# A change to a kernel

A Trainium2 kernel in Tile. Each change is traced through the code before it is run; then its result is given, and at the end why.

## The inputs

From the reference program:

~~~python
D_MODEL = 1024
BATCH = 1
SEQ = 256
DEPTH = 2
HEAD_DIM = 64
N_RET_HEADS = 6
N_ATTN_HEADS = 6
N_GMLP_GROUPS = 4
GMLP_GROUP_DIM = 64
RET_WIDTH = N_RET_HEADS * HEAD_DIM
ATTN_WIDTH = N_ATTN_HEADS * HEAD_DIM
GMLP_WIDTH = N_GMLP_GROUPS * GMLP_GROUP_DIM
MIX_WIDTH = RET_WIDTH + ATTN_WIDTH + GMLP_WIDTH
IN_PROJ_WIDTH = 4 * RET_WIDTH + 3 * ATTN_WIDTH + 2 * GMLP_WIDTH
RET_CHUNK = 128
GMLP_CHUNK = 128
DILATED_PATTERNS = ((128, 1), (512, 4), (2048, 16))
ROPE_THETA = 10000.0
FFN_HIDDEN = ((8 * D_MODEL + 3 * 256 - 1) // (3 * 256)) * 256
EPS = 1e-6
DEPTH_2 = 1
GRID_W = 64
CTX_LEN = 256
SSD_EXPAND = 2
D_INNER = SSD_EXPAND * D_MODEL
SSD_HEADDIM = 64
SSD_HEADS = D_INNER // SSD_HEADDIM
SSD_GROUPS = 4
SSD_STATE = 128
SSD_CONV = 5
SSD_CHUNK = 128
D_BC = SSD_GROUPS * SSD_STATE
D_XBC = D_INNER + 2 * D_BC
POOL_WINDOWS = (2, 4, 8, 16)
POOL_WIDTH = D_MODEL
POOL_GROUPS = len(POOL_WINDOWS)
POOL_GROUP_DIM = POOL_WIDTH // POOL_GROUPS
MOE_GROUPS = 4
def setup_inputs(seed=0):
    out = dict(first_inputs(seed))
    for name, value in second_inputs(seed + 1).items():
        if name != "x":
            out[name + "_2"] = value
    return out
def setup_inputs(seed=0):
    import zlib
    import numpy as np
    out = dict(_drawn_inputs(seed))
    spreads = {}
    factors = {'ctx_2': 8.0,
     'c_ctx_2': 8.0,
     'b_gate_2': 6.802,
     'conv_b_2': 57.187,
     'd_skip_2': 64.0,
     'ssd_norm_g_2': 5.235,
     'ln2_b_2': 2.971,
     'b_router_group_2': 20.561,
     'b_router_expert_2': 8.0}
    for name, (base, spread) in spreads.items():
        noise = np.random.default_rng([zlib.crc32(name.encode()), seed]).standard_normal(out[name].shape)
        drawn = base * np.exp(spread * noise) if base else spread * noise
        out[name] = __import__('jax').numpy.asarray(drawn.astype(out[name].dtype))
    for name, factor in factors.items():
        out[name] = (out[name] * factor).astype(out[name].dtype)
    return out
~~~

## The kernel

This version passes the check below. Parts that the changes do not touch are left out, as marked.

~~~python
import math
from contextlib import ExitStack
import numpy as np
import concourse.bass as bass
import concourse.tile as tile
from concourse import mybir
F32 = mybir.dt.float32
F32R = mybir.dt.float32r
I32 = mybir.dt.int32
AF = mybir.ActivationFunctionType
OP = mybir.AluOpType
AX = mybir.AxisListType
PSUM = bass.MemoryType.PSUM
P = 128
S = 256
D = 1024
DEPTH = 2
NH = 6
HD = 64
FFN = 2816
NJ = FFN // P
EPS1 = 1e-6
EPS2 = 1e-5
ALPHA = 2.0 ** 0.25
NE = 32
CAP = 64
RING = 5
NSPL = 4
NA4 = 18
NA2 = 5
# ... lines 31 to 37 stand in the diff
YS = (1.5, 2.0, 1.5, 1.0, 1.5, 1.5, 1.5, 1.5, 1.5, 1.5)
VBB_AT = (2, 3, 5, 7)
# ... lines 40 to 45 stand in the diff
V_GFFN = 16
V_BS = 32
V_CW = 40
V_CB = 160
V_BG = 184
V_PS = 200
V_NG = 208
V_C = 224
V_LG = 240
V_LB = 248
V_N = 256
C_UF = 0
C_UB = 128
C_SF = 256
C_SB = 384
C_INV = 512
C_ID = 544
C_IO64 = 672
C_IO8 = 736
C_N = 744
R_DTB = 0
R_ALOG = 64
R_DSK = 128
R_BR = 160
R_N = 196
def consts():
    p = np.arange(P)
    c = np.zeros((P, C_N), np.float32)
    c[:, C_ID:C_ID + P] = np.eye(P)
    c[:, C_UF:C_UF + P] = p[:, None] <= p[None, :]
    c[:, C_UB:C_UB + P] = p[:, None] >= p[None, :]
    c[:, C_SF:C_SF + P] = p[:, None] > p[None, :]
    c[:, C_SB:C_SB + P] = p[:, None] < p[None, :]
    t = np.arange(S)[:, None]
    s = np.arange(S)[None, :]
# ... lines 81 to 166 left out
Z_ORDER = ("aq", "ak", "gg", "av", "rq", "rk", "rv", "rg")
# ... lines 168 to 170 left out
        self.gen, self.due, self.after, self.done = gen, 0.0, None, False
class Pair:
    def __init__(self, hi, lo):
        self.hi, self.lo = hi, lo
    def h(self, k):
        return self.hi[k // 4][:, k % 4, :]
    def l(self, k):
        return self.lo[k // 4][:, k % 4, :]
    def two(self, k):
        a = k % 4
        return self.hi[k // 4][:, a:a + 2, :], self.lo[k // 4][:, a:a + 2, :]
class Emit:
    def __init__(self, ctx, tc, A, out):
# ... lines 184 to 201 left out
        self.hip = ec(tc.tile_pool(name="hip", bufs=NSPL))
        self.lop = ec(tc.tile_pool(name="lop", bufs=NSPL))
# ... lines 204 to 226 left out
    def spawn(self, gen):
        t = Task(gen)
        self.tasks.append(t)
        self.step(t)
        return t
# ... lines 232 to 250 left out
    def join(self, t):
        while not t.done:
            due = [x for x in self.tasks if x.after is None or x.after.done]
            x = min(due, key=lambda x: x.due)
            self.clk = max(self.clk, x.due)
            self.step(x)
# ... lines 257 to 262 left out
    def tr(self, out, src, ident=None):
# ... lines 264 to 270 left out
    def start_plan(self, plan):
        self.plan = plan
        self.start_experts()
        self.il = self.live = self.isp = self.half_i = self.nsp = 0
        self.iu = 0
        self.ready_halves, self.pending_lo = [], []
        self.loaded = {}
        self.pump_loads()
    def pump_loads(self):
        while self.il < len(self.plan) and self.live < RING:
            kind, key, src, n = self.plan[self.il]
            raw = self.rawp.tile([P, 2048], F32, tag="raw", name=f"raw_{self.il}")
            self.nc.sync.dma_start(raw[:, :n], src)
            self.loaded[self.il] = raw
            self.il += 1
            self.live += 1
        while self.il == len(self.plan) and self.live < RING and RING_A <= self.rr < RING_A + RING:
            self.prefetch()
            self.live += 1
    def pump(self):
        self.pump_loads()
        while self.pending_lo:
            lo, src, hi, eng = self.pending_lo.pop(0)
            eng.tensor_tensor(lo, src, hi.bitcast(F32), op=OP.subtract)
        while self.nsp < NSPL:
            while self.isp < len(self.plan) and self.plan[self.isp][0] == "raw":
                self.isp += 1
            if self.isp >= len(self.plan) or self.isp not in self.loaded:
                break
            kind, key, src, n = self.plan[self.isp]
            raw = self.loaded[self.isp]
            h = n // 2
            self.n += 1
            hi = self.hip.tile([P, 1024], F32R, tag="hi", name=f"hi_{self.n}")[:, :h]
            lo = self.lop.tile([P, 1024], F32R, tag="lo", name=f"lo_{self.n}")[:, :h]
            s = raw[:, self.half_i * h:(self.half_i + 1) * h]
            if key[0] == "vo":
                sv = s.rearrange("p (k n) -> p k n", n=512)
# ... lines 309 to 315 stand in the diff
            if self.half_i == 2:
                self.half_i = 0
                del self.loaded[self.isp]
                self.isp += 1
                self.live -= 1
                self.pump_loads()
    def half(self, key, i):
        self.pump()
        if any(p[2] is self.ready_halves[0][2] for p in self.pending_lo):
            self.pump()
        k, j, hi, lo = self.ready_halves.pop(0)
        assert (k, j) == (key, i), (k, j, key, i)
        return hi, lo
    def done(self, n=1):
        self.nsp -= n
    def raw(self, key):
        while self.plan[self.iu][1] != key:
            assert self.plan[self.iu][0] != "raw", (self.plan[self.iu][1], key)
            self.iu += 1
        if self.iu not in self.loaded:
            self.pump_loads()
        t = self.loaded.pop(self.iu)
        self.iu += 1
        return t
    def raw_done(self):
        self.live -= 1
        self.pump_loads()
    def ps(self, pool):
        self.n += 1
        return pool.tile([P, 512], F32, tag=pool.name, name=f"{pool.name}{self.n}_{self.ph}")
    def pA(self):
        return self.ps(self.pa)
    def pB(self):
        return self.ps(self.pb)
    def pT(self):
        return self.ps(self.pt)
    def a4(self, name, dt=F32):
        self.n += 1
        return self.ar.tile([P, 1024], dt, tag="a4", name=f"{name}_{self.n}")
    def b4(self, name):
        self.n += 1
        return self.ar2.tile([P, 1024], F32, tag="b4", name=f"{name}_{self.n}")
    def m(self, n=512, dt=F32):
        self.n += 1
        return self.mp.tile([P, 512], dt, tag="m", name=f"m_{self.n}")[:, :n]
    def small(self, a, b=None):
        self.n += 1
        v = self.smp.tile([P, 16], F32, tag="sm", name=f"sm_{self.n}")[:, :a * (b or 1)]
        return v if b is None else v.rearrange("p (a b) -> p a b", b=b)
    def quarter(self, name, dt=F32R):
        return self.a4(name, dt).rearrange("p (k s) -> p k s", k=4)
    def pair(self, name):
        return Pair([self.quarter(name + "h"), self.quarter(name + "h")],
                    [self.quarter(name + "l"), self.quarter(name + "l")])
    def split(self, src, hi, lo):
        self.nc.scalar.activation(hi, src, AF.Copy)
        self.nc.vector.tensor_tensor(lo, src, hi.bitcast(F32), op=OP.subtract)
# ... lines 373 to 383 stand in the diff
        return [[self.x[t][:, n * 512:(n + 1) * 512] for n in range(2)] for t in range(2)]
    def natural(self, X, ps, key, n, kh, first, last):
        for i in range(2):
            hi, lo = self.half(key, i)
            for t in range(2):
                sl = slice(t * P, (t + 1) * P)
                for k in range(2):
                    kk = 4 * kh + 2 * i + k
                    c = slice(k * n, (k + 1) * n)
                    self.mm3(ps[t], X.h(kk)[:, sl], X.l(kk)[:, sl], hi[:, c], lo[:, c],
                             first and i == 0 and k == 0, last and i == 1 and k == 1)
            self.done()
    def natural_last(self, X, ps, key, n, kh):
        w = [self.half(key, i) for i in range(2)]
        for t in range(2):
            sl = slice(t * P, (t + 1) * P)
            for k in range(4):
                hi, lo = w[k // 2]
                c = slice((k % 2) * n, (k % 2 + 1) * n)
                self.mm3(ps[t], X.h(4 * kh + k)[:, sl], X.l(4 * kh + k)[:, sl], hi[:, c], lo[:, c], False, k == 3)
        self.done(2)
    def columns(self, ps, key, i, xs):
        hi, lo = self.half(key, i)
        n = len(xs)
        for k, (xh, xl) in enumerate(xs):
            c = slice(k * P, (k + 1) * P)
            self.mm3(ps, hi[:, c], lo[:, c], xh, xl, k == 0, k == n - 1)
        self.done()
    def transposes(self, src, k0):
        ps = self.pT()
        for k in range(2):
            for t in range(2):
                self.tr(ps[:, k * 256 + t * P:k * 256 + (t + 1) * P], src[t][:, (k0 + k) * P:(k0 + k + 1) * P])
        return ps.rearrange("p (k s) -> p k s", k=2)
    def scaled_split(self, ps, X, o, g):
# ... lines 419 to 423 left out
    def transpose_scaled(self, src, X, gcol, k0=0, k1=8, dst0=None):
# ... lines 425 to 429 left out
    def make_plan(self):
        A = self.A
        p = []
        def w(key, src, n=2048):
            p.append(("w", key, src, n))
        def r(key, src, n=2048):
            p.append(("raw", key, src, n))
        def ada(i):
            r(("ada", i), A["vada"][i // 8, i % 8])
        def fill(i):
            for f in FILLS[i]:
                w(("cx", f), A["vx"][f])
        def down(l, jj):
            w(("wdn", l, jj), A["wdn"][l, jj])
        for l in range(DEPTH):
            u = 0
            for nm in Z_ORDER:
                for kh in range(2):
                    if nm == "gg":
                        w(("z", l, nm, kh), A["wzb"][l, kh])
                    else:
                        w(("z", l, nm, kh), A["wza"][l, Z_INDEX[nm], kh], 1536)
# ... lines 452 to 470 left out
        for k, u in MIX_ORDER:
# ... lines 472 to 475 left out
            else:
                w(("vb" if u >= 8 else "vx", u), A["vx"][u])
# ... lines 478 to 492 left out
        return p
    def rope_tables(self):
        nc, per = self.nc, self.pr
        pf = self.small(2)
        nc.vector.tensor_copy(pf, self.pos)
        def t2():
            return self.m(64).rearrange("p (t i) -> p t i", t=2)
        ang, nf, w = t2(), t2(), t2()
        for t in range(2):
            nc.vector.tensor_scalar(ang[:, t, :], self.cst[:, C_INV:C_INV + 32], pf[:, t:t + 1], None, op0=OP.mult)
        ni = per.tile([P, 2, 32], I32, name="ni")
        nc.vector.tensor_scalar(nf, ang, 1.0 / (2.0 * math.pi), None, op0=OP.mult)
        nc.vector.tensor_copy(ni, nf)
        nc.vector.tensor_copy(nf, ni)
        c1 = 6.28125
        c2 = math.floor((2 * math.pi - c1) * 2 ** 21) / 2 ** 21
        c3 = 2 * math.pi - c1 - c2
        yield 0.5
        for c in (c1, c2, c3):
            nc.vector.scalar_tensor_tensor(ang, nf, -c, ang, op0=OP.mult, op1=OP.add)
        yield 0.5
        lim = 3.1415925
        self.cs = per.tile([P, 2, 2, 2, 32], F32, name="cos_sin")
        self.csr = per.tile([P, 2, 2, 2, 32], F32, name="cos_sin_r")
        for off, i in ((math.pi / 2, 0), (0.0, 1)):
            v = t2()
            nc.vector.tensor_scalar(v, ang, off, None, op0=OP.add)
            for s in (1.0, -1.0):
                nc.vector.tensor_scalar(w, v, s * math.pi, -s * 2.0 * math.pi,
                                        op0=OP.is_gt if s > 0 else OP.is_lt, op1=OP.mult)
                nc.vector.tensor_tensor(v, v, w, op=OP.add)
                yield 0.2
            nc.vector.tensor_scalar(v, v, -lim, lim, op0=OP.max, op1=OP.min)
            yield 0.5
            for j in range(2):
# ... lines 528 to 534 stand in the diff
            sl = slice(n * 512, (n + 1) * 512)
            for t in range(2):
                o = self.m()
                nc.vector.scalar_tensor_tensor(o, ps[t][n], s1[:, t:t + 1], g[:, sl], op0=OP.mult, op1=OP.mult)
                (nc.gpsimd, nc.vector)[t].tensor_tensor(self.x[t][:, sl], self.x[t][:, sl], o, op=OP.add)
            yield YP[1]
    def gain_row(self, row):
        g = self.a4("gain")
        self.nc.gpsimd.dma_start(g, self.A["rows"][row:row + 1, :].partition_broadcast(P))
# ... lines 544 to 550 stand in the diff
        for t in range(2):
            nc.vector.tensor_scalar(xn[t], self.x[t], s1[:, t:t + 1], None, op0=OP.mult)
        yield YP[3]
        yield from self.transpose_scaled(xn, hx, V_GFFN + 8 * l)
# ... lines 555 to 566 stand in the diff
    def rope(self, ps, dst):
        nc = self.nc
        rot = [self.m(384), self.m(384)]
        for t in range(2):
            tmp = self.m(384)
            pv, rv, tv = (a.rearrange("p (h e i) -> p h e i", h=NH, e=2) for a in (ps[t], rot[t], tmp))
            nc.vector.tensor_tensor(rv, pv, self.csr[:, t, 0][:, None].to_broadcast([P, NH, 2, 32]), op=OP.mult)
            for e in range(2):
                nc.vector.tensor_tensor(tv[:, :, e, :], pv[:, :, 1 - e, :],
                                        self.csr[:, t, 1, e][:, None, :].to_broadcast([P, NH, 32]), op=OP.mult)
            nc.gpsimd.tensor_tensor(rot[t], rot[t], tmp, op=OP.add)
        yield 4.0
        for p0, np_ in ((0, 2), (2, 1)):
            pt = self.pT()
            for p in range(np_):
                for t in range(2):
                    self.tr(pt[:, p * 256 + t * P:p * 256 + (t + 1) * P], rot[t][:, (p0 + p) * P:(p0 + p + 1) * P])
            nc.scalar.activation(dst[:, p0:p0 + np_, :], pt[:, :np_ * 256].rearrange("p (a s) -> p a s", a=np_), AF.Copy)
            yield 0.8
    def group_norm(self, dst, src, t, ng, wait, first=0.0):
        nc = self.nc
        if first:
            yield first
        m, r = self.small(t, ng), self.small(t, ng)
        sv = self.m(t * ng * 64).rearrange("p (t g d) -> p t g d", t=t, g=ng)
        nc.vector.tensor_reduce(m, src, axis=AX.X, op=OP.add)
        nc.vector.tensor_scalar(m, m, 1.0 / 64.0, None, op0=OP.mult)
        nc.vector.tensor_tensor(src, src, m[:, :, :, None].to_broadcast([P, t, ng, 64]), op=OP.subtract)
        nc.scalar.activation(sv, src, AF.Square)
        yield wait[0]
        nc.vector.tensor_reduce(r, sv, axis=AX.X, op=OP.add)
        self.rstd(r.rearrange("p t g -> p (t g)"), r.rearrange("p t g -> p (t g)"), 1.0 / 64.0, EPS1, t * ng)
        yield wait[1]
        nc.vector.tensor_tensor(dst, src, r[:, :, :, None].to_broadcast([P, t, ng, 64]), op=OP.mult)
    def weigh(self, py, j, sT, v, h):
# ... lines 602 to 607 left out
    def retention(self, qT, kT, vv, tv, ry):
        nc = self.nc
        def scores(p):
# ... lines 611 to 616 left out
            for i in range(2):
# ... lines 618 to 623 left out
                cur.append((sT, h))
# ... lines 625 to 628 left out
        py = None
        for p in range(3):
# ... lines 631 to 637 left out
            if p > 0:
                h0, nh = (0, 4) if p == 1 else (4, 2)
                for t in range(2):
                    nc.scalar.activation(ry[:, t, h0:h0 + nh, :], py[:, t, 0:nh, :], AF.Copy)
                rn = ry[:, :, h0:h0 + nh, :]
                self.trn.append(self.spawn(self.group_norm(rn, rn, 2, nh, (1.0, 1.5), 1.0)))
    def attention(self, qT, kT, v, tv, Y):
        nc = self.nc
        mx, den = self.small(2, NH), self.small(2, NH)
        def scores(p):
# ... lines 648 to 653 left out
            for i in range(2):
# ... lines 655 to 661 left out
                cur.append((s, h))
# ... lines 663 to 680 left out
        py = None
        for p in range(3):
# ... lines 683 to 692 left out
            for s, h in cur:
                pts.append((turn(s), h))
# ... lines 695 to 698 left out
            if p > 0:
                h0, nh = (0, 4) if p == 1 else (4, 2)
                for t in range(2):
                    nc.vector.tensor_tensor(Y[t][:, Y_ATT + h0 * 64:Y_ATT + (h0 + nh) * 64].rearrange("p (h d) -> p h d", h=nh),
                                            py[:, t, 0:nh, :], den[:, t, h0:h0 + nh, None].to_broadcast([P, nh, 64]), op=OP.mult)
            yield 0.5
    def gmlp(self, l, ps, Y):
# ... lines 706 to 709 left out
        for t in range(2):
            nc.scalar.activation(gv[:, t].rearrange("p g d -> p (g d)"), ps[t][:, 256:512], AF.Gelu_apprx_tanh,
                                 scale=self.rs[:, t:t + 1])
            nc.scalar.activation(u[:, t, :], ps[t][:, 0:256], AF.Gelu_apprx_tanh, scale=self.rs[:, t:t + 1])
        yield 1.5
        yield from self.group_norm(vg.rearrange("p g t d -> p t g d"), gv, 2, 4, (3.0, 4.0))
# ... lines 716 to 718 left out
            self.mm(pm[:, g * 128:(g + 1) * 128], self.wsT[:, (l * 4 + g) * P:(l * 4 + g + 1) * P],
                    vg[:, g].rearrange("p t d -> p (t d)"))
        yield 0.5
        for g in range(4):
            c = V_BS + l * 4 + g
            for t in range(2):
                nc.vector.scalar_tensor_tensor(Y[t][:, Y_GM + g * 64:Y_GM + (g + 1) * 64],
                                               pm[:, g * 128 + t * 64:g * 128 + (t + 1) * 64],
                                               self.vec[:, c:c + 1], u[:, t, g * 64:(g + 1) * 64],
                                               op0=OP.add, op1=OP.mult)
    def layer(self, l):
        nc = self.nc
        self.ph = "z%d" % l
        hx = self.hx
        Y = [self.a4("Y"), self.a4("Y")]
        g = self.gain_row(l)
        qk, tq, vv = {}, {}, {}
        u = 0
        yx = Pair([], [])
        def y_front():
            yield ta
            yield tg
            yx.hi.append(self.quarter("yh"))
            yx.lo.append(self.quarter("yl"))
            for k0 in (0, 2):
                ps = self.transposes(Y, k0)
                self.split(ps, *yx.two(k0))
                yield 0.5
        def y_back():
            yield tr
            yx.hi.append(self.quarter("yh"))
            yx.lo.append(self.quarter("yl"))
            for k0, h0, h1 in ((4, 0, 4), (6, 4, 6)):
                yield self.trn[h0 // 4]
                for t in range(2):
# ... lines 754 to 760 stand in the diff
        for nm in Z_ORDER:
            n = 512 if nm == "gg" else 384
            ps = [self.pA()[:, :n], self.pA()[:, :n]]
            for kh in range(2):
                self.natural(hx, ps, ("z", l, nm, kh), n, kh, kh == 0, kh == 1)
# ... lines 766 to 771 stand in the diff
            elif nm[1] == "v":
                vv[nm] = self.a4(nm)[:, :768].rearrange("p (t d) -> p t d", t=2)
                for t in range(2):
                    nc.scalar.activation(vv[nm][:, t, :], ps[t], AF.Copy, scale=self.rs[:, t:t + 1])
            elif nm == "gg":
                tg = self.spawn(self.gmlp(l, ps, Y))
            else:
                srg, th = [self.m(384), self.m(384)], [self.m(384), self.m(384)]
                for t in range(2):
                    nc.scalar.activation(th[t], ps[t], AF.Tanh, scale=self.rsh[:, t:t + 1])
                    nc.scalar.activation(srg[t], ps[t], AF.Copy, scale=self.rsh[:, t:t + 1])
                for t in range(2):
                    nc.vector.scalar_tensor_tensor(srg[t], th[t], 1.0, srg[t], op0=OP.add, op1=OP.mult)
            if nm == "av":
                def att():
                    yield tq["ak"]
                    yield from self.attention(qk["aq"], qk["ak"], vv["av"], tq["ak"], Y)
                ta = self.spawn(att())
            if nm == "rk":
                ry = self.a4("ry")[:, :768].rearrange("p (t h d) -> p t h d", t=2, h=NH)
                trv = Task(None)
                self.trn = []
                def ret():
                    yield tq["rk"]
                    yield ta
                    yield from self.retention(qk["rq"], qk["rk"], vv, trv, ry)
                tr = self.spawn(ret())
            if nm == "rv":
                trv.done = True
                tf = self.spawn(y_front())
        self.ph = "wo%d" % l
        self.cxs = self.cxs if l else None
        tc = self.spawn(self.ctx_prep()) if l == 0 else None
        self.join(tf)
        tb = self.spawn(y_back())
# ... lines 807 to 815 left out
        self.join(tb)
        self.natural(yx, [po[0][0], po[1][0]], ("wo", l, 0, 1), 512, 1, False, True)
        self.natural_last(yx, [po[0][1], po[1][1]], ("wo", l, 1, 1), 512, 1)
        if tc is not None:
            self.join(tc)
# ... lines 821 to 823 left out
        def chain():
            yield from self.post_add(po, g)
            yield from self.ffn_norm(l, hx)
        t = self.spawn(chain())
        self.fill(2 * l)
        self.join(t)
        self.hold = False
        pf = [[self.pA() for _ in range(2)] for _ in range(2)]
        def down(jj, last=False):
            key = ("wdn", l, jj)
            if last:
                w = [self.half(key, kt) for kt in range(2)]
            for a in range(2):
                if not last:
                    w = {a: self.half(key, a)}
# ... lines 839 to 848 left out
                self.done(2)
        fs = {}
        g = self.gain_row(2 + l)
        xs = [(hx.h(k), hx.l(k)) for k in range(8)]
        for j in range(NJ):
            pg, pu = self.pB()[:, :256], self.pB()[:, :256]
            self.columns(pg, ("wgu", l, j), 0, xs)
            f = self.m()
            nc.scalar.activation(f[:, 0:256], pg, AF.Tanh, scale=0.5)
            nc.vector.scalar_tensor_tensor(f[:, 0:256], f[:, 0:256], 1.0, pg, op0=OP.add, op1=OP.mult)
            self.columns(pu, ("wgu", l, j), 1, xs)
            nc.vector.scalar_tensor_tensor(f[:, 256:512], f[:, 0:256], 0.5, pu, op0=OP.mult, op1=OP.mult)
            fr = self.m(dt=F32R)
            self.split(f[:, 256:512], fr[:, 0:256], fr[:, 256:512])
            fs[j] = (fr[:, 0:256], fr[:, 256:512])
            if j % 2 == 1 and j < 16:
                self.ada_step()
            if j % 2 == 0 and 2 <= j:
                down(j // 2 - 1)
        down(NJ // 2 - 1, True)
        return pf, g
    def start(self):
        nc, A = self.nc, self.A
        self.hx = self.pair("h")
        self.ada_start()
        self.join(self.spawn(self.transpose_scaled(self.x, self.hx, V_GMIX)))
        self.pump()
        self.pump()
        self.masks = [self.b4("dm"), self.b4("dm")]
        self.dmask = lambda h: self.masks[h // 4][:, (h % 4) * 256:(h % 4 + 1) * 256]
        self.ab = self.masks[1][:, 512:896]
        self.wsT = self.b4("wsT")
        nc.scalar.dma_start(self.cst[:, C_UF:C_INV], A["cst"][:, C_UF:C_INV])
        nc.scalar.dma_start(self.wsT, A["wsT"])
        nc.scalar.dma_start(self.masks[1][:, :896], A["dmask"][:, 1024:1920])
        nc.scalar.dma_start(self.masks[0], A["dmask"][:, 0:1024])
        nc.scalar.dma_start(self.rsm, A["rsm"].partition_broadcast(P))
# ... lines 886 to 892 stand in the diff
            nc.gpsimd.tensor_tensor(wv, wv, self.cst[:, C_UF:C_UF + P][:, None, :].to_broadcast([P, 8, P]), op=OP.mult)
        self.spawn(rest())
    def first_block(self):
        for l in range(DEPTH):
            pf, g = self.layer(l)
            self.hx = self.pair("h")
            def chain():
                yield from self.post_add(pf, g)
                if l + 1 < DEPTH:
                    yield from self.z_norm(l + 1, self.hx)
                else:
                    yield from self.mix_input(self.hx)
            self.hold = True
            t = self.spawn(chain())
            self.fill(2 * l + 1)
            self.join(t)
            self.hold = False
    def ada_start(self):
        nc, A, per = self.nc, self.A, self.pr
        self.modT = per.tile([P, 2, 4, 4], F32, name="modT")
        self.csil = per.tile([P, 8, 32], F32, name="csil")
        nc.gpsimd.memset(self.csil, 0.0)
        th = self.small(8)
        for i in range(2):
            c = self.vec[:, V_C + 8 * i:V_C + 8 * i + 8]
            nc.scalar.activation(th, c, AF.Tanh, scale=0.5)
            nc.vector.scalar_tensor_tensor(self.csil[:, :, i], th, 1.0, c, op0=OP.add, op1=OP.mult)
        nc.vector.tensor_scalar(self.csil, self.csil, 0.5, None, op0=OP.mult)
        self.ada_i = 0
        self.ada_row(0)
    def ada_row(self, r):
        self.modrow = self.m()
        self.nc.vector.memset(self.modrow, 0.0)
        for j in range(4):
            self.nc.scalar.dma_start(self.modrow[32 * j:32 * j + 2], self.A["bada"][j, :, r])
    def ada_step(self):
        nc = self.nc
        r, k = divmod(self.ada_i, 8)
        raw = self.raw(("ada", self.ada_i))
        ps = self.pT()
# ... lines 933 to 935 left out
        nc.vector.tensor_tensor(self.modrow, self.modrow, ps, op=OP.add)
        self.ada_i += 1
        if k == 7:
            if r == 0:
                self.spawn(self.mod_columns(self.modrow))
# ... lines 941 to 948 left out
        src = self.md_dram[r:r + 1, j // 512:j // 512 + 2, :].rearrange("a j n -> a (j n)")
# ... lines 950 to 960 left out
    def dt_raw(self, xs, key):
        ps = self.pB()[:64, :S]
        for i in range(2):
            hi, lo = self.half(key, i)
            for k in range(4):
                c = slice(k * 64, (k + 1) * 64)
                self.mm3(ps, hi[:, c], lo[:, c], *xs[4 * i + k], i == 0 and k == 0, i == 1 and k == 3)
# ... lines 968 to 975 left out
        ps = self.pT()
# ... lines 977 to 998 left out
        self.nc.scalar.activation(b[:, 0:256], ps, AF.Copy)
        self.nc.scalar.activation(b[:, 256:512], b[:, 0:256], AF.Identity, scale=self.vec[:, V_CW + ct * 5 + 2:V_CW + ct * 5 + 3],
                                  bias=self.vec[:, V_CB + ct:V_CB + ct + 1])
        return b
    def conv_rest(self, b, ct, dst=None, wait=YC):
        nc = self.nc
        u, acc = b[:, 0:256], b[:, 256:512]
        for k in (0, 1, 3, 4):
            d = k - 2
            o0, o1 = max(0, -d), S - max(0, d)
            w = self.vec[:, V_CW + ct * 5 + k:V_CW + ct * 5 + k + 1]
            nc.vector.scalar_tensor_tensor(acc[:, o0:o1], u[:, o0 + d:o1 + d], w, acc[:, o0:o1], op0=OP.mult, op1=OP.add)
        yield wait[0]
        nc.scalar.activation(u, acc, AF.Tanh)
        yield wait[1]
        nc.vector.scalar_tensor_tensor(acc if dst is None else dst, u, 1.0, acc, op0=OP.add, op1=OP.mult)
        yield wait[2]
        return acc
    def halve_conv(self):
        v = self.vec[:, V_CW:V_PS]
        self.nc.vector.tensor_scalar(v, v, 0.5, None, op0=OP.mult)
    def fill(self, i):
        ph, self.ph = self.ph, "cx"
        for f in FILLS[i]:
            self.ctx_unit(f)
        self.ph = ph
    def ctx_prep(self):
        nc = self.nc
        nc.sync.dma_start(self.sg_dram.rearrange("b r q t -> (b r) (q t)"), self.A["cseg"])
        raw = self.raw("ctxT")
        rv = raw.rearrange("p (k s) -> p k s", k=8)
        mT = self.modT[:, 1].rearrange("p j t -> p (j t)")
        X = self.pair("c")
        self.cdt = None
        self.cbn = self.b4("cbn").rearrange("p (t g n) -> p t g n", t=2, g=4)
# ... lines 1034 to 1045 stand in the diff
            yield 0.5
# ... lines 1047 to 1053 stand in the diff
            self.mm(o, self.cst[:, C_SF:C_SF + P], a[:, t, 0:32], True, t == 1)
            if t == 0:
                self.mm(o, self.ones, a[:, 1, 0:32], False, True)
            o = ps[:, t * 64 + 32:t * 64 + 64]
            self.mm(o, self.cst[:, C_SB:C_SB + P], a[:, t, 32:64], True, t == 0)
            if t == 1:
                self.mm(o, self.ones, a[:, 0, 32:64], False, True)
        nc.scalar.activation(self.cwt, ps[:, :128].rearrange("p (t h) -> p t h", t=2), AF.Exp)
        nc.vector.tensor_tensor(self.cwt, self.cwt, dt, op=OP.mult)
    def ctx_unit(self, u):
        for i in range(2):
            ps = self.pB()[:, :256]
            self.columns(ps, ("cx", u), i, self.cxs)
            self.cq.append((2 * u + i, self.conv_start(ps, 2 * u + i)))
    def ctx_rows(self):
        nc = self.nc
        while sum(self.cn.values()) < 20:
            if self.hold or not self.cq:
                yield 1.0
                continue
            ct, b = self.cq.pop(0)
            xT = yield from self.conv_rest(b, ct, None, YB)
            pt = self.pT()
            for t in range(2):
                self.tr(pt[:, t * P:(t + 1) * P], xT[:, t * P:(t + 1) * P])
            pv = pt[:, :256].rearrange("p (t c) -> p t c", t=2)
            if ct >= 16:
                nc.scalar.activation(self.cbn[:, :, ct - 16, :], pv, AF.Copy)
            else:
                xw = self.m().rearrange("p (t d h e) -> p t d h e", t=2, d=2, h=2)
                for d in range(2):
                    wv = self.cwt[:, :, d * 32 + 2 * ct:d * 32 + 2 * ct + 2]
                    nc.vector.tensor_tensor(xw[:, :, d], pv.rearrange("p t (h e) -> p t h e", h=2),
                                            wv[:, :, :, None].to_broadcast([P, 2, 2, 64]), op=OP.mult)
                yield 3.0
# ... lines 1089 to 1096 left out
    def mix_input(self, hx):
        nc = self.nc
        mT = self.modT[:, 0].rearrange("p j t -> p (j t)")
        lo = None
        for k0 in range(0, 8, 2):
# ... lines 1102 to 1106 left out
            hi, l = hx.two(k0)
            nc.scalar.activation(hi, tv, AF.Copy)
            if lo:
                nc.vector.tensor_tensor(*lo, op=OP.subtract)
            lo = l, tv, hi.bitcast(F32)
            yield 1.0
        nc.vector.tensor_tensor(*lo, op=OP.subtract)
    def ssd_prep(self, pd):
# ... lines 1115 to 1126 left out
        yield from self.dt_a(pd, dt, a)
        yield 9.0
        ps = self.pT()
# ... lines 1130 to 1142 left out
        ps = self.pT()
# ... lines 1144 to 1152 left out
    def ssd(self, g, tx):
        nc, cst, m = self.nc, self.cst, self.m
        h0 = 8 * g
# ... lines 1156 to 1173 left out
        ps = self.pT()
# ... lines 1175 to 1184 left out
        for d in range(2):
            (nc.vector, nc.gpsimd)[d].tensor_tensor(
                xd[d].rearrange("p (c h e) -> p c h e", c=2, h=8), xs.rearrange("p c (h e) -> p c h e", h=8),
                dt[:, :, d * 32 + h0:d * 32 + h0 + 8, None].to_broadcast([P, 2, 8, 64]), op=OP.mult)
        yield 1.0
        s1 = self.a4("s1").rearrange("p (d x) -> p d x", d=2)
        xt = [m(), m()]
        for d in range(2):
            o = 128 + 32 * d + h0
# ... lines 1194 to 1217 left out
        def cross(c, d):
            cs = slice(c * P, (c + 1) * P)
            po = self.pA()
            self.mm(po, CT[:, g, cs], (s0 if c == d else s1)[:, d])
            tmp = m()
            o = c * 64 + d * 32 + h0
# ... lines 1224 to 1226 left out
        def skip(c):
            nc.gpsimd.tensor_tensor(v8(acc[c]), v8(xs[:, c]), hb(self.rsm[:, R_DSK + h0:R_DSK + h0 + 8]), op=OP.mult)
# ... lines 1229 to 1233 left out
        for d in range(2):
            o = 192 + 32 * d + h0
            nc.gpsimd.tensor_tensor(v8(s1[:, d]), v8(s0[:, d]), hb(ex[:, o:o + 8]), op=OP.mult)
        yield YS[2]
        masks(1)
        py = self.pA()
# ... lines 1240 to 1244 left out
        for d in range(2):
            pst = self.pA()
            self.mm(pst, bn[:, d, :], xt[d])
            nc.vector.tensor_tensor(s1[:, d], s1[:, d], pst, op=OP.add)
# ... lines 1249 to 1258 left out
        py = self.pA()
# ... lines 1260 to 1274 left out
    def mix(self):
# ... lines 1276 to 1284 left out
        def xbc(u):
            for i in range(2):
                ct = 2 * u + i
                ps = self.pB()[:, :256]
                self.columns(ps, ("vb" if u >= 8 else "vx", u), i, xs8)
                def rows(ct, b):
                    yield 0.4
                    if ct >= 16:
                        yield from self.conv_rest(b, ct, (bt, cT)[(ct - 16) // 4][:, ct % 4, :])
                        return
                    xT = yield from self.conv_rest(b, ct)
# ... lines 1296 to 1300 left out
                tx[ct] = self.spawn(rows(ct, self.conv_start(ps, ct)))
        pzs = {}
        def z_unit(u):
# ... lines 1304 to 1319 left out
            self.tz[g] = self.spawn(gate())
        self.tz = {g: Task(None) for g in range(4)}
        for k, u in MIX_ORDER:
            if k == "d":
                tdt = self.spawn(self.ssd_prep(self.dt_raw(xs8, "vdt")))
# ... lines 1325 to 1332 left out
            if u < 8 and u % 2:
                g = u // 2
                deps = [tdt] + [tx[4 * g + i] for i in range(4)] + [tx[16 + g], tx[20 + g]]
                self.tssd[g] = self.spawn(self.ssd(g, deps))
# ... lines 1337 to 1374 left out
        def ya_steps():
            for g in range(4):
                yield self.tssd[g]
                yield 1.0
                ya.hi.append(self.quarter("ah"))
                ya.lo.append(self.quarter("al"))
# ... lines 1381 to 1384 left out
            s1 = self.small(2)
            nc.vector.tensor_reduce(s1, self.ss, axis=AX.X, op=OP.add)
            self.rstd(s1, s1, 1.0 / 2048.0, EPS2, 2)
            dg = m(S)
            for t in range(2):
                nc.vector.tensor_scalar(dg[:, t * P:(t + 1) * P], self.ident, s1[:, t:t + 1], None, op0=OP.mult)
# ... lines 1391 to 1396 left out
        ty = self.spawn(ya_steps())
        tc = self.spawn(self.expert_columns())
        tp = self.spawn(pool_steps())
        for j in range(8):
# ... lines 1401 to 1406 left out
            if j == 1:
                self.join(tp)
# ... lines 1409 to 1420 left out
        self.join(ty)
        self.join(tc)
        self.ph = "br"
        mx = self.pair("mx")
        for j in range(8):
# ... lines 1426 to 1428 left out
            for i in range(2):
                hi, lo = self.half(("vba", j), i)
                for k in range(8):
                    kk = 8 * i + k
                    c = slice(k * P, (k + 1) * P)
                    self.mm3(pr, hi[:, c], lo[:, c], ya.h(kk), ya.l(kk), kk == 0, kk == 15)
# ... lines 1435 to 1447 left out
        for t in range(2):
            for n in range(2):
                xv = self.x[t][:, n * 512:(n + 1) * 512]
                hi, lo = ax[t, n] = self.m(dt=F32R), self.m(dt=F32R)
                nc.scalar.activation(hi, xv, AF.Copy, scale=ALPHA)
                nc.vector.scalar_tensor_tensor(lo, xv, ALPHA, hi.bitcast(F32), op0=OP.mult, op1=OP.subtract)
# ... lines 1454 to 1462 left out
        for t in range(2):
            sl = slice(t * P, (t + 1) * P)
            for n in range(2):
                for k in range(4):
                    hi, lo = w[2 * n + k // 2]
                    c = slice((k % 2) * 512, (k % 2 + 1) * 512)
                    self.mm3(po[t][n], mx.h(4 + k)[:, sl], mx.l(4 + k)[:, sl], hi[:, c], lo[:, c], False, k == 3)
# ... lines 1470 to 1501 left out
    def stats_begin(self, src):
        st = self.small(2, 6)
        self.nc.vector.bn_stats(st[:, 0, :], src)
        return st
    def stats_end(self, st, src, neg=True):
        nc = self.nc
        mv, nm = self.small(2), self.small(1)
# ... lines 1509 to 1517 left out
        nc.gpsimd.tensor_tensor(nm, m, r, op=OP.mult)
        return nm, r
    def expert_input(self, po):
# ... lines 1521 to 1536 left out
        for t in range(2):
            st.append(self.stats_begin(po[t][0]))
            nc.scalar.activation(x[t][:, c[0]], po[t][0], AF.Copy)
            nc.vector.tensor_copy(x[t][:, c[1]], po[t][1])
            sc.append(self.stats_end(st[t], po[t][1]))
# ... lines 1542 to 1545 left out
        for t in range(2):
            nm, r = sc[t]
            nc.vector.tensor_scalar(x[t], x[t], r, nm, op0=OP.mult, op1=OP.add)
            nc.scalar.activation(self.nh[t], x[t], AF.Copy)
            nc.vector.scalar_tensor_tensor(rb[:, t], self.wsum, nm, self.rsm[:, R_BR:R_BR + 36], op0=OP.mult, op1=OP.add)
# ... lines 1551 to 1563 left out
    def route(self, ps, rb, sc):
# ... lines 1565 to 1567 left out
        gl, el = self.small(2, 4), m(64)
# ... lines 1569 to 1573 left out
        v = [self.small(8), self.small(8)]
        o = [m(64).rearrange("p (r e) -> p r e", e=8) for _ in range(2)]
        c, b = m(64).rearrange("p (r e) -> p r e", e=8), self.small(8)
        io = self.io8[:, None, :].to_broadcast([P, 8, 8])
        gmx, cg, bg, og = self.small(2), self.small(2, 4), self.small(2), self.small(2, 4)
# ... lines 1579 to 1603 left out
        ps = self.pT()
# ... lines 1605 to 1614 left out
        ge, pg, w1, w2, d8 = self.small(2, 4), self.small(2), self.small(2), self.small(2), self.small(2, 4)
# ... lines 1616 to 1626 left out
        for oi, w in zip(o, (w1, w2)):
            ww = self.small(2, 4)
# ... lines 1629 to 1631 left out
        mx = self.small(1)
# ... lines 1633 to 1655 left out
    def start_experts(self):
        a, hl = (self.ar, "a4"), ((self.hip, "hi"), (self.lop, "lo"))
        self.ring = [(a, a)] * RING_A + [(self.rawp,)] * RING + [hl] * NSPL + [(a, a)] * RING_B
        self.rr = 0
        self.moe_plan = [(nm, e, hf) for e0 in range(0, NE, 2)
                         for nms in (("weg", "weu"), ("wed",)) for hf in range(2) for nm in nms for e in (e0, e0 + 1)]
        self.im = 0
        self.moe_q = []
    def prefetch(self, n=1):
        for _ in range(n):
            nm, e, hf = self.moe_plan[self.im]
            self.im += 1
            self.moe_q.append(self.fetch(self.A[nm][e, hf]))
# ... lines 1669 to 1695 left out
    def moe(self):
# ... lines 1697 to 1708 left out
        for q in range(8):
# ... lines 1710 to 1714 left out
            for pr in range(2):
# ... lines 1716 to 1725 left out
                gs = self.small(1)
# ... lines 1727 to 1729 left out
                for hf in range(2):
                    for nm, pp in (("weg", pg), ("weu", pu)):
# ... lines 1732 to 1757 left out
                for n in range(2):
# ... lines 1759 to 1768 left out
                    else:
                        yh, yl = m(dt=F32R), m(dt=F32R)
                        self.split(yg, yh, yl)
                        ye.append((yh, yl))
# ... lines 1773 to 1775 left out
        with self.tc.If(n > CAP):
# ... lines 1777 to 1780 left out
            self.finish(self.x_halves(), rows)
# ... lines 1782 to 1791 left out
    def overflow(self, n, r):
# ... lines 1793 to 1795 left out
        def weight(nm, e, i, k):
            w = m()
            nc.sync.dma_start(w, A[nm][bass.ds(e, 1), i].rearrange("a p n -> p (a n)")[:, k * 512:(k + 1) * 512])
# ... lines 1799 to 1801 left out
        with tc.For_i(0, NE, 1) as e:
# ... lines 1803 to 1807 left out
            pc, gc = self.small(2), self.small(2)
# ... lines 1809 to 1831 left out
            gs = self.small(1)
            nc.vector.tensor_copy(gs[0:64], pgs[0:64, 0:1])
            pg, pu = self.pB(), self.pB()
            for nm, pp in (("weg", pg), ("weu", pu)):
                for kk in range(8):
                    w = weight(nm, e, kk // 4, kk % 4)
# ... lines 1838 to 1871 left out
def kernel(**inputs):
    import concourse.bacc as bacc
    from concourse.bass_utils import run_bass_kernel_spmd
    nc = bacc.Bacc("TRN2", target_bir_lowering=False, num_devices=1)
    arrays, A = {}, {}
    for name, a in prep(inputs).items():
        key = f"in_{name}_dram"
        arrays[key] = a
        A[name] = nc.dram_tensor(key, a.shape, mybir.dt.from_np(a.dtype), kind="ExternalInput").ap()
# ... lines 1881 to 1885 left out
~~~

## The check

Each version is built for the chip and then run in the instruction-level simulator with its race detector on. The run must end, and the outputs must be finite and agree with the reference within bounds. A version can fail by a data race, a semaphore race, a deadlock, NaN or inf, wrong values, a read of memory that it has not written, or a refusal by the build. The simulator fills memory that was never written with NaN and refuses most reads of bytes that still belong to an earlier tile. Tile gives a tile its slot at its first write; tiles of one tag take their slots in the order in which the code first writes them, while other ready work may be reordered; a deadlock over slots is found when the kernel is built.

## Change 1, to the kernel above

~~~diff
--- before.py
+++ after.py
@@ -31,7 +31,7 @@
 NM = 11
 RING_A = 4
 RING_B = 3
-POOL_LO = ("cx", "vb")
+POOL_LO = (("cx", 1), ("vb", 1))
 YC = (4.0, 1.5, 1.5)
 YB = (6.0, 3.0, 3.0)
 YP = (2.3, 2.2, 1.5, 3.0)
@@ -40,6 +40,9 @@
 BR_A = (1, 3)
 MIX_ORDER = tuple((c[0], int(c[1:])) for c in "x8 x9 x10 d0 x11 x0 x1 z0 z1 x2 x3 z2 z3 x4 x5 z4 z5 x6 x7 z6 z7".split())
 YD = 1.5
+YX = (3.0, 1.0, 1.5, 8.0)
+YR = (2.0,2.0)
+YQ = (1.5, 1.5, 2.0, 1.5)
 Z_CHUNKS = (("aq", 1536), ("ak", 1920), ("av", 2304), ("rq", 0), ("rk", 384), ("rv", 768), ("rg", 1152))
 Y_ATT, Y_GM, Y_RET = 0, 384, 640
 V_GMIX = 0
@@ -309,7 +312,7 @@
                 g = self.gate_row[:, key[1] * 512:(key[1] + 1) * 512]
                 self.nc.gpsimd.tensor_tensor(sv, sv, g[:, None, :].to_broadcast([P, 2, 512]), op=OP.mult)
             self.nc.scalar.activation(hi, s, AF.Copy)
-            self.pending_lo.append((lo, s, hi, self.nc.gpsimd if key[0] in POOL_LO and self.half_i else self.nc.vector))
+            self.pending_lo.append((lo, s, hi, self.nc.gpsimd if (key[0], self.half_i) in POOL_LO else self.nc.vector))
             self.ready_halves.append((key, self.half_i, hi, lo))
             self.nsp += 1
             self.half_i += 1
@@ -373,11 +376,12 @@
     def rstd(self, out, ssq, scale, eps, n):
         self.nc.vector.tensor_scalar(out, ssq, scale, eps, op0=OP.mult, op1=OP.add)
         self.nc.gpsimd.tensor_tensor(out, out, self.neg_half[:, :n], op=OP.pow)
-    def sumsq(self, src):
+    def sumsq(self, src, wait):
         ss, s1, junk = self.small(2, 2), self.small(2), self.m()
         for t in range(2):
             for n in range(2):
                 self.nc.scalar.activation(junk, src[t][n], AF.Square, accum_out=ss[:, t, n:n + 1])
+        yield wait
         self.nc.vector.tensor_tensor(s1, ss[:, :, 0], ss[:, :, 1], op=OP.add)
         return s1
     def x_halves(self):
@@ -528,7 +532,7 @@
                 nc.scalar.activation(self.cs[:, :, i, j, :], v, AF.Sin, scale=-1.0 if j == 0 and i == 1 else 1.0)
     def post_add(self, ps, g):
         nc = self.nc
-        s1 = self.sumsq(ps)
+        s1 = yield from self.sumsq(ps, YQ[0])
         self.rstd(s1, s1, 1.0 / D, EPS1, 2)
         yield YP[0]
         for n in range(2):
@@ -544,7 +548,7 @@
         return g
     def ffn_norm(self, l, hx):
         nc = self.nc
-        s1 = self.sumsq(self.x_halves())
+        s1 = yield from self.sumsq(self.x_halves(), YQ[1])
         self.rstd(s1, s1, 1.0 / D, EPS1, 2)
         yield YP[2]
         xn = [self.a4("xn"), self.a4("xn")]
@@ -555,12 +559,13 @@
     def z_norm(self, l, hx):
         nc = self.nc
         yield from self.transpose_scaled(self.x, hx, V_GMIX + 8 * l)
-        self.z_scales()
+        self.tzs = self.spawn(self.z_scales())
     def z_scales(self):
         nc = self.nc
-        self.rs = self.sumsq(self.x_halves())
+        self.rs = yield from self.sumsq(self.x_halves(), YQ[2])
+        self.rsh = self.small(2)
         self.rstd(self.rs, self.rs, 1.0 / D, EPS1, 2)
-        self.rsh = self.small(2)
+        yield YQ[3]
         nc.vector.tensor_scalar(self.rsh, self.rs, 0.5, None, op0=OP.mult)
         for t in range(2):
             nc.vector.tensor_scalar(self.csr[:, t], self.cs[:, t], self.rs[:, t:t + 1], None, op0=OP.mult)
@@ -754,7 +759,7 @@
                     (nc.vector, nc.gpsimd)[t].tensor_tensor(
                         Y[t][:, Y_RET + h0 * 64:Y_RET + h1 * 64].rearrange("p (h d) -> p h d", d=64), ry[:, t, h0:h1],
                         srg[t][:, h0 * 64:h1 * 64].rearrange("p (h d) -> p h d", d=64), op=OP.mult)
-                yield 1.0
+                yield YR[h0 // 4]
                 ps = self.transposes(Y, k0)
                 self.split(ps, *yx.two(k0))
                 yield 0.5
@@ -766,6 +771,8 @@
                 if l == 0 and 3 <= u < 11:
                     self.ada_step()
                 u += 1
+            if nm == "aq" and l:
+                self.join(self.tzs)
             if nm[1] in "qk":
                 qk[nm] = self.a4(nm)[:, :768].rearrange("p (a s) -> p a s", a=3)
                 tq[nm] = self.spawn(self.rope(ps, qk[nm]))
@@ -886,7 +893,7 @@
         nc.scalar.dma_start(self.vr, A["vr"])
         def rest():
             yield from self.rope_tables()
-            self.z_scales()
+            yield from self.z_scales()
             self.halve_conv()
             yield 4.0
             wv = self.wsT.rearrange("p (g t) -> p g t", t=P)
@@ -1034,12 +1041,13 @@
         self.cwt = self.pr.tile([P, 2, 64], F32, name="cwt")
         self.cq, self.hold, self.cn = [], True, {g: 0 for g in range(6)}
         self.spawn(self.ctx_rows())
+        yield YX[0]
         for k in range(8):
             nc.vector.tensor_scalar(rv[:, k, :], rv[:, k, :], mT[:, 8 + k:9 + k], mT[:, k:k + 1], op0=OP.mult, op1=OP.add)
             if k % 4 == 3:
-                yield 1.5
+                yield YX[1]
                 self.split(rv[:, k - 3:k + 1, :], X.hi[k // 4], X.lo[k // 4])
-                yield 2.0
+                yield YX[2]
         self.raw_done()
         self.cxs = [(X.h(k), X.l(k)) for k in range(8)]
         while self.cdt is None:
@@ -1047,7 +1055,7 @@
         b = self.m(256)
         dt, a = (b[:, i * 128:(i + 1) * 128].rearrange("p (t h) -> p t h", t=2) for i in range(2))
         yield from self.dt_a(self.cdt, dt, a)
-        yield 5.0
+        yield YX[3]
         ps = self.pT()
         for t in range(2):
             o = ps[:, t * 64:t * 64 + 32]
~~~

### Trace

1. The hunks, in order.
- a. `POOL_LO` becomes `(("cx", 1), ("vb", 1))`; read in `pump`.
- b. New constants `YX`, `YR`, `YQ`: yield amounts only.
- c. `pump`: the engine for the `lo` subtract is chosen by `(key[0], self.half_i) in POOL_LO`; tags "hi", "lo", "raw" in SBUF.
- d. `sumsq` becomes a generator, with `yield wait` between the four Square activations and the add; tags "sm" (`ss`, `s1`) and "m" (`junk`).
- e, f. `post_add` and `ffn_norm` call it by `yield from`, with `YQ[0]` and `YQ[1]`.
- g. `z_norm` spawns `z_scales` as `self.tzs`. `z_scales` moves the `self.rsh` tile() call up one line and yields `YQ[3]` before writing `rsh` and `csr`.
- h. `y_back`: yield 1.0 becomes `YR[h0 // 4]`.
- i. `layer`: `self.join(self.tzs)` after the "aq" matmuls, when `l` is nonzero.
- j. `rest` in `start`: `yield from self.z_scales()`.
- k. `ctx_prep`: a new `yield YX[0]`; 1.5 to 1.0, 2.0 to 1.5, 5.0 to 8.0.

2. Hunks a, c. `half_i` is 0 or 1 at this line. The old test was true for keys "cx" and "vb" at `half_i` 1, and the new test is true for the same two pairs. The engine choice is identical.

3. Hunks b, h. `h0` is 0 and 4, so the indices are 0 and 1 of a two-entry `YR`. `YQ` is read at 0 to 3 and `YX` at 0 to 3, all in range. All four callers printed for `sumsq` or `z_scales` use `yield from` or `spawn`; a caller in the left-out lines cannot be checked.

4. Hunks d, e, f. The generators decide emission order, and Tile derives dependencies from that order. In `post_add` the sequence stays Square, add, `rstd`, scale, inside one generator, so each read of `ss` and `s1` is still emitted after its write. The PSUM tiles `po` and `pf` have the same readers; `self.join(t)` precedes the next `pA()` calls in both places. The yield lets other tasks write "sm" and "m" tiles between the writes of `ss` and `s1`. The pool sizes stand in left-out lines, so no slot count can be formed.

5. Hunks g, i, layer 1. Is `rs`, `rsh` or `csr` read before the spawned task emits its writes? `spawn` steps once, up to the yield in `sumsq`; the chain then ends and `layer(1)` starts. The "aq" matmuls read `hx` and weights only. `join(self.tzs)` runs the task to its end before `self.spawn(self.rope(ps, qk[nm]))`, so `csr`, `rs` and `rsh` are all written ahead of the first rope. The next write of `self.x` is in `post_add`, long after the Squares. Layer 0's ropes emitted their reads of `csr` at their spawns, before `layer(1)` starts. Layer 1 is closed by the join.

6. Hunk j, layer 0. The join is guarded by `and l`, so layer 0 has none. `rest` is spawned at the end of `start`, and must have emitted `tensor_scalar(self.csr[:, t], ...)` before the "aq" rope. `rope` has no yield ahead of `tensor_tensor(rv, pv, self.csr[:, t, 0]...)`, so this read is emitted at the spawn, directly after the two `natural` calls of "aq".

7. The clock needed, by the yields of `rope_tables`: 0.5 + 0.5, then per table 0.2 + 0.2 + 0.5 = 0.9, twice: 2.8 in total. The printed tail has the Sin activation under `for j` with no further yield. In the passing code `z_scales` ran whole in the step at 2.8. After the change the Squares are emitted at 2.8, the add and `rstd` at 2.8 + 2.0 = 4.8, and the writes of `rsh` and `csr` at 4.8 + 1.5 = 6.3.

8. The clock available. Between the spawn of `rest` and the "aq" rope no `join` is printed: `first_block` calls `layer(0)`, which does `a4`, `gain_row` and the matmuls. The "aq" unit holds 2 `kh` × 2 halves × 2 `t` × 2 `k` = 16 `mm3` calls at 384 columns. The lines of `mm` that advance `self.clk` are left out. What the printed code fixes is a lower bound: since the passing version reads `csr` there, the clock advances by at least 2.8 over this stretch. A float32r hi/lo triple would be 48 matmuls. The Trainium skill, "TensorE: Matmul & The Clock Gate", gives about N/2.4 ns per warm matmul, 0.16 µs at 384 columns, near 7.7 µs for 48. If yields count modelled microseconds at that rate, 6.3 fits with about 1.4 to spare; the step granularity can only add delay, and there are seven resumptions to 4.8 and one more to 6.3. The printed lines do not prove this margin.

9. What follows if the margin fails. `self.csr` is allocated in `rope_tables` from `self.pr` before 2.8, so the name exists. The rope's multiply would be emitted before any write of `csr`, a read of a tile with no writer. Tile derives dependencies from that order, so this ends as an unwritten read. `self.rs` is first read at "gg", the third unit, and `rsh` at "rg", the last; both come after two or more further units of matmuls and are far past 6.3.

10. The moved `self.small(2)` for `rsh`. The slot comes at the first write, which is the `tensor_scalar` after `yield YQ[3]`. Other "sm" tiles may now be first written between `rs` and `rsh`: in layer 0 none from `attention` or `group_norm` yet, and in layer 1 those of background tasks only. `rs` and `rsh` are last read at "rg", as before. `halve_conv` moves to 6.3 and the `wsT` masking to 10.3; the first reader of `wsT` is in `gmlp` after yields of 1.5, 3.0 and 4.0 from the third unit, and the convolution weights are first read in `fill(0)`. Both orders hold with a wide gap.

11. Hunk k. `mT` is first read 3.0 later than before, which can only move it further behind `mod_columns`. The delays before `self.cxs` is set: old 2 × (1.5 + 2.0) = 7.0, new 3.0 + 2 × (1.0 + 1.5) = 8.0. The raw slot is held 1.0 longer before `raw_done()`. `cdt` is set in left-out lines 807 to 815, and `ctx_prep` polls `while self.cdt is None`. `self.join(tc)` precedes `fill(0)`, so `cxs` and `cwt` are written before `ctx_unit` and `ctx_rows` use them. The longer yield of 8.0 shifts one `pT()` tile and keeps `b`, one "m" slot, live a little longer; its readers are inside the same generator. How lines 807 to 815 wait for `cxs` is not printed.

12. Weighing. No operand, engine, shape or tag is new, and Tile supplies all semaphores, so races and illegal operands find no footing. No fault is certain on the printed lines. The riskiest access is the rope's read of `self.csr` in layer 0, which has no closing join and depends on the clock reaching 6.3 within the 16 `mm3` calls of "aq"; the estimate in step 8 favours that, narrowly. In layer 1 the same read is closed by `self.join(self.tzs)`. Second in rank is a slot deadlock on "sm" or "m" from the changed interleaving. The forecast is a pass, with an unwritten read of `csr` as the likeliest failure.

Verdict before the run: it passes the check (chance of passing: 62 in 100).

### Result

The version read memory that it had not written, or went out of bounds.

~~~text
RuntimeError: Attempt to read data for sbuf tensor cos_sin_r_246 (id: 51) accessed memory that's uninitialized
~~~

## Trying a fix

Step 9 names this failure: `cos_sin_r_246` is `self.csr`, read by layer 0's "aq" rope before `z_scales` emits its write, so step 8's margin was not there. The join guarded by `and l` must also cover layer 0, through a marker that `rest` sets after `z_scales`.

~~~diff
--- before.py
+++ after.py
@@ -772,5 +772,5 @@
                     self.ada_step()
                 u += 1
-            if nm == "aq" and l:
+            if nm == "aq":
                 self.join(self.tzs)
             if nm[1] in "qk":
@@ -892,7 +892,9 @@
         nc.scalar.dma_start(self.rsm, A["rsm"].partition_broadcast(P))
         nc.scalar.dma_start(self.vr, A["vr"])
+        self.tzs = Task(None)
         def rest():
             yield from self.rope_tables()
             yield from self.z_scales()
+            self.tzs.done = True
             self.halve_conv()
             yield 4.0
~~~

The join now steps `rest` until `z_scales` has emitted `rs`, `rsh` and `csr`, whatever the clock says, and only then is the "aq" rope spawned. `Task(None)` with `done` set by hand is already used for `trv`. It adds no tile. The join may move the clock forward, which shifts later interleaving; a slot deadlock, or a second early read hidden so far in the left-out lines, is the remaining risk. Chance of passing: 85 in 100.

The patched version passed the check.

The pass confirms that a join before the "aq" rope in layer 0 closes the read, and that neither a second early read nor a slot deadlock appears in this check; the patched version was not run on a chip. The patch cures the fault. It gives up no part of the change, only the freedom to emit the rope before `z_scales` ends. The join for layer 1 was not tested alone.

## Why change 1 failed

The rule comes from the code and the message: Tile derives dependencies from Python emission order, and a read emitted ahead of a tile's first write meets bytes that the tile has not written. Before the change no join stood there either; timing protected the lines, since `z_scales()` ran whole after the eight yields of `rope_tables`.

A chip would be harmed too (not run): the same program multiplies the layer 0 queries by stale SBUF bytes.

The trace in hindsight. Steps 6 and 7 found the unguarded read and the correct 6.3. Step 8 went wrong: "If yields count modelled microseconds at that rate, 6.3 fits with about 1.4 to spare". It took nothing off for the step granularity: over the layer 0 "aq" matmuls a task is resumed only after an `mm3` call, and its next yield counts from there, so each resumption can add delay. Step 12 let that guess decide, against step 8's own "The printed lines do not prove this margin."

The printed code gave two signs. No printed line orders the layer 0 write, and the same diff adds a join for layer 1, where only 3.5 of yields is outstanding, which suggests that 6.3 was unsafe.

Step 8 also miscounted: nine resumptions reach 4.8 and ten reach 6.3, where it has seven and eight. Step 3 counted four printed callers of `sumsq` and `z_scales`, but there are five: `post_add`, `ffn_norm`, `z_scales`, `z_norm` and `rest`. Step 10 put the last read of `rs` at "rg"; the printed "rg" branch reads only `rsh`, and the last unit printed to read `rs` is "rv". The last two of these slips do not bear on the fault. The slot deadlock ranked second appeared in neither version, and the patched version keeps the same timed yields.

To carry over. When a change adds yields ahead of a write in a spawned generator, check that every first reader, in each layer, is emitted after that write: for example later in the same generator, or behind a `join` or a `yield` on that task or on a marker that it sets. A join guarded off for one layer leaves that read resting on the emitter's clock, and an estimated margin does not close it.
